# A change to a kernel

A Trainium2 kernel in Tile. Each change is traced through the code before it is run; then its result is given, and at the end why.

## The inputs

From the reference program:

~~~python
D_MODEL = 1024
BATCH = 1
SEQ = 2048
DEPTH = 1
HEAD_DIM = 128
DN_HEADS = D_MODEL // 256
DN_WIDTH = DN_HEADS * HEAD_DIM
CONV_WIDTH = 4
CHUNK = 64
SWA_GROUPS = ((128, 1), (512, 4), (2048, 16))
N_GROUPS = 3
SWA_HEADS = D_MODEL // 256
SWA_WIDTH = SWA_HEADS * HEAD_DIM
ROPE_DIM = HEAD_DIM // 4
ROPE_THETA = 500000.0
N_BRANCHES = 2
EPS = 1e-6
NEG_INF = -1e30
IN_SIZES = (3 * DN_WIDTH, DN_WIDTH, DN_HEADS, DN_HEADS,
            N_GROUPS * SWA_WIDTH, N_GROUPS * SWA_WIDTH, N_GROUPS * SWA_WIDTH, SWA_WIDTH,
            N_BRANCHES * D_MODEL)
IN_COLS = sum(IN_SIZES)
kernel_name = "hybrid_gated_deltanet_dilated_swa_block"
_drawn_inputs = setup_inputs
def setup_inputs(seed: int = 0) -> dict:
    key = jax.random.key(seed)
    ks = jax.random.split(key, 13)
    f32 = jnp.float32
    x = jax.random.normal(ks[0], (BATCH, SEQ, D_MODEL), f32)
    norm_w = 1.0 + 0.02 * jax.random.normal(ks[1], (DEPTH, D_MODEL), f32)
    w_in = jax.random.normal(ks[2], (DEPTH, D_MODEL, IN_COLS), f32) * D_MODEL ** -0.5
    conv_w = jax.random.normal(ks[3], (DEPTH, CONV_WIDTH, 1, 3 * DN_WIDTH), f32) * CONV_WIDTH ** -0.5
    dn_a_log = jnp.log(jax.random.uniform(ks[4], (DEPTH, DN_HEADS), f32, 1.0, 16.0))
    dn_dt_bias = 0.1 * jax.random.normal(ks[5], (DEPTH, DN_HEADS), f32)
    dn_norm_w = 1.0 + 0.02 * jax.random.normal(ks[6], (DEPTH, HEAD_DIM), f32)
    q_norm_w = 1.0 + 0.02 * jax.random.normal(ks[7], (DEPTH, N_GROUPS, HEAD_DIM), f32)
    k_norm_w = 1.0 + 0.02 * jax.random.normal(ks[8], (DEPTH, N_GROUPS, HEAD_DIM), f32)
    w_branch_dn = jax.random.normal(ks[9], (DEPTH, DN_WIDTH, D_MODEL), f32) * DN_WIDTH ** -0.5
    w_branch_swa = jax.random.normal(ks[10], (DEPTH, SWA_WIDTH, D_MODEL), f32) * SWA_WIDTH ** -0.5
    w_out = jax.random.normal(ks[11], (DEPTH, D_MODEL, D_MODEL), f32) * D_MODEL ** -0.5
    return {"x": x, "norm_w": norm_w, "w_in": w_in, "conv_w": conv_w, "dn_a_log": dn_a_log,
            "dn_dt_bias": dn_dt_bias, "dn_norm_w": dn_norm_w, "q_norm_w": q_norm_w, "k_norm_w": k_norm_w,
            "w_branch_dn": w_branch_dn, "w_branch_swa": w_branch_swa, "w_out": w_out}
def setup_inputs(seed=0):
    import zlib
    import numpy as np
    out = dict(_drawn_inputs(seed))
    spreads = {}
    factors = {'norm_w': 5.165,
     'dn_a_log': 3.44,
     'dn_dt_bias': 8.0,
     'dn_norm_w': 8.0,
     'q_norm_w': 8.0,
     'k_norm_w': 8.0}
    for name, (base, spread) in spreads.items():
        noise = np.random.default_rng([zlib.crc32(name.encode()), seed]).standard_normal(out[name].shape)
        drawn = base * np.exp(spread * noise) if base else spread * noise
        out[name] = __import__('jax').numpy.asarray(drawn.astype(out[name].dtype))
    for name, factor in factors.items():
        out[name] = (out[name] * factor).astype(out[name].dtype)
    return out
~~~

## The kernel

This version passes the check below. Parts that the changes do not touch are left out, as marked.

~~~python
import numpy as np
from contextlib import ExitStack
import concourse.bass as bass
from concourse import mybir
F32 = mybir.dt.float32
F32R = mybir.dt.float32r
AF = mybir.ActivationFunctionType
ALU = mybir.AluOpType
PSUM = bass.MemoryType.PSUM
P = 128
T = 2048
D = 1024
KT = D // P
NB = 4
H = 4
# ... lines 16 to 19 left out
RECW = 704
# ... lines 21 to 23 left out
OPS = ("A11", "A12", "A21", "A22", "S1", "S2", "S3", "S4")
SLOT = {"A11": (2, 0), "A12": (2, 1), "A21": (3, 0), "A22": (3, 1), "S1": (0, 0), "S2": (0, 1), "S3": (1, 0), "S4": (1, 1)}
FN = ("B11", "B12", "B21", "B22")
HOME = {"S1": "A11", "S2": "A12", "S3": "A21", "S4": "A22"}
PROD = (("A11", "a", True, "B11"), ("S2", "b", True, "T2"), ("A12", "a", False, "B21"), ("S3", "b", False, "T3"),
        ("S1", "c", True, "T1"), ("A22", "b", False, "T4"), ("S4", "c", False, "B22"))
PROD_I = {p[3]: i for i, p in enumerate(PROD)}
# ... lines 31 to 38 left out
def dr(ap, off, dims):
    return bass.AP(tensor=ap.tensor, offset=ap.offset + off, ap=[list(d) for d in dims])
class Net:
# ... lines 42 to 44 left out
    def scratch(self, name, shape):
        return self.tc.dram_tile(shape, F32, name=name)
    def setup(self):
        tc, nc, ctx, i = self.tc, self.nc, self.ctx, self.i
        self.cp = cp = ctx.enter_context(tc.tile_pool(name="const", bufs=1))
        hp = ctx.enter_context(tc.tile_pool(name="hp", bufs=1))
        self.hh = hp.tile([P, NB, KT, 512], F32R, name="hh")
        self.hl = hp.tile([P, NB, KT, 512], F32R, name="hl")
        self.hhf = self.hh.bitcast(F32)
        self.ident = cp.tile([P, P], F32, name="ident")
# ... lines 55 to 60 left out
        self.gcscr = self.scratch("gcscr", [2 * H * T])
        self.nbscr = self.scratch("nbscr", [H * T])
        self.rec = self.scratch("rec", [16, P, H, RECW])
        self.lscr = self.scratch("lscr", [H * 32, 64, 64])
        self.vscr = self.scratch("vscr", [H * 32, 64, 64])
        self.tscr = self.scratch("tscr", [H * 32, 64, 64])
        self.odn = self.scratch("odn", [T, H * P])
        self.zscr = self.scratch("zscr", [8, P, T])
        self.gscr = self.scratch("gscr", [16, P, T])
        self.qks = [[self.scratch(f"qks{h}{g}", [T, 256]) for g in range(G)] for h in range(H)]
        self.vs = [self.scratch(f"vs{g}", [T, 512]) for g in range(G)]
        self.opd = {(p, op, x): self.scratch(f"opd{p}{op}{x}", [P, 4, 512])
                    for p, op in ((0, "A11"), (0, "A12"), (0, "A21"), (0, "A22"), (1, "A21")) for x in range(2)}
# ... lines 74 to 79 stand in the diff
    def slot(self, op):
        n, h = SLOT[op]
        return tuple(a[:, n, 4 * h:4 * h + 4, :] for a in (self.hh, self.hl))
    def opd_ap(self, p, op, x, j=None):
        if j is None:
            return dr(self.opd[p, op, x], 0, [[2048, P], [512, 4], [1, 512]])
        return dr(self.opd[p, op, x], j * P, [[2048, P], [512, 4], [1, P]])
    def save(self, p, op):
        for x, t in enumerate(self.slot(op)):
            self.nc.sync.dma_start(self.opd_ap(p, op, x), t.bitcast(F32))
    def restore(self, p, op, n, h):
        for x, t in enumerate((self.hh, self.hl)):
            self.nc.sync.dma_start(t[:, n, 4 * h:4 * h + 4, :].bitcast(F32), self.opd_ap(p, op, x))
    def ap_setup(self, ap, up):
# ... lines 94 to 96 left out
        for e in range(2):
            self.ring.append(tuple(self.wp0[2 * e + x] for x in range(2)))
            self.ring.append(tuple(a[:, 3, 0:4, e * 256:(e + 1) * 256] for a in (self.hh, self.hl)))
        self.raw = {}
        self.W = {}
        self.xt, self.xc, self.dg, self.st, self.xs = {}, {}, {}, {}, {}
        self.ones = up.tile([P, P], F32, name="ones", bufs=1)
        self.nw = up.tile([P, KT], F32, name="nw", bufs=1)
        nc.vector.memset(self.ones, 1.0)
    def x_nat(self, m):
        if m < 16:
            self.xt[m] = self.up.tile([P, D], F32, name="xt", bufs=1)
            self.nc.sync.dma_start(self.xt[m], dr(self.i["x"], P * ORDER[m] * D, [[D, P], [1, D]]))
    def x_chan(self, m):
# ... lines 111 to 114 left out
        self.nc.sync.dma_start(t[:, :, :256], dr(self.i["xcol"], P * ORDER[m] * D, [[D, P], [256, 4], [1, 256]]))
        self.xc[m] = t
    def x_part(self, m, half):
        return self.xc[m][:, 2 * half:2 * half + 2, :256].rearrange("p a (b c) -> p a b c", c=P)
    def x_stat(self, m):
        nc = self.nc
        xt = self.xt.pop(m)
        st = self.st[m] = self.up.tile([P, 2], F32, name="xst", bufs=9)
        nc.scalar.activation(xt, xt, AF.Square, accum_out=st[:, 0:1])
        nc.gpsimd.tensor_scalar(out=st[:, 0:1], in0=st[:, 0:1], scalar1=1.0 / D, scalar2=EPS,
                                op0=ALU.mult, op1=ALU.add)
        nc.gpsimd.tensor_tensor(out=st[:, 1:2], in0=st[:, 0:1], in1=self.mhalf[:, 0:1], op=ALU.pow)
    def x_diag(self, m):
        dg = self.dg[m] = self.up.tile([P, P], F32, name="dg", bufs=2)
        self.nc.scalar.activation(dg, self.ident, AF.Identity, scale=self.st.pop(m)[:, 1:2])
    def x_rows(self, m):
        pt = self.ps.tile([P, 512], F32, name="tp", bufs=2)
        self.nc.tensor.matmul(pt[:, :P], self.ones, self.dg.pop(m), start=True, stop=True)
# ... lines 133 to 144 left out
        return self.up.tile([P, 512], F32R, name="hold", bufs=6)
# ... lines 146 to 149 left out
        for half in range(2):
# ... lines 151 to 163 left out
        eng.tensor_tensor(out=l4, in0=self.x_part(m, half), in1=h4.bitcast(F32), op=ALU.subtract)
# ... lines 165 to 167 left out
    def x_sums(self, m, part):
        V = self.nc.vector
# ... lines 170 to 172 left out
        def new(op, x, y, how):
            s = self.xsum[op] = self.held().bitcast(F32).rearrange("p (a b c) -> p a b c", b=2, c=P)
            V.tensor_tensor(out=s, in0=x, in1=y, op=how)
# ... lines 176 to 209 left out
        pr = self.ps.tile([P, 512], F32, name="mm", bufs=4)
        for _ in range(count):
# ... lines 212 to 216 left out
    def w_load(self, u, name):
        kind, g, hs = self.seq[u][1:] if u != "f" else ("v", 2, None)
        i, c = int(name[1]) - 1, int(name[2]) - 1
        raw = self.raw[u, name] = self.ap.tile([P, 4, 264], F32, name="wr", bufs=5)
# ... lines 221 to 227 left out
    def w_sums(self, gi):
        u, i = self.where(gi)
        V, r = self.nc.vector, self.raw
        sub = lambda o, a, b: V.tensor_tensor(out=o[:, :, :256], in0=a[:, :, :256], in1=b[:, :, :256], op=ALU.subtract)
        if i == 1:
            r[u, "T1"] = b11 = r.pop((u, "B11"))
            sub(b11, r[u, "B12"], b11)
            t2 = r[u, "T2"] = self.ap.tile([P, 4, 264], F32, name="wr", bufs=5)
# ... lines 236 to 250 left out
    def w_low(self, gi, eng=None):
# ... lines 252 to 254 left out
        eng = eng or (self.nc.gpsimd if name in ("T2", "T3", "T4") else self.nc.vector)
        eng.tensor_tensor(out=l, in0=self.raw[u, name][:, :, :w], in1=h.bitcast(F32), op=ALU.subtract)
        if u == "f" or name in ("T1", "T3", "T4", "B22"):
            self.raw.pop((u, name))
        if u != "f":
            def park():
                for x, a in enumerate((h, l)):
                    self.nc.sync.dma_start(dr(self.wdr[7 * self.pair[u] + PROD_I[name]][x], 0, [[1024, P], [256, 4], [1, 256]]),
                                           a.bitcast(F32))
# ... lines 264 to 302 left out
    def consume(self, u, tok, c, b, pr, add=None):
        nc, ap = self.nc, self.ap
        p, kind, g, hs = self.seq[u]
# ... lines 306 to 317 left out
        src, wait = pr, 0
        if add is not None:
            nc.vector.tensor_tensor(out=flat, in0=pr, in1=add, op=ALU.add)
            src, wait = flat, 2
# ... lines 322 to 333 left out
        def turn():
            G = nc.gpsimd
            t1 = self.up.tile([P, 4, 2, 16], F32, name="t1", bufs=1)
            t2 = self.up.tile([P, 4, 2, 16], F32, name="t2", bufs=1)
# ... lines 338 to 352 left out
    def evict(self, u, i, b, pr):
        nc, hold = self.nc, self.hold
# ... lines 355 to 357 left out
        elif i in (1, 3):
            n = "u2" if i == 1 else "u3"
            t = hold[n, b] = self.held().bitcast(F32)
            nc.vector.tensor_tensor(out=t, in0=pr, in1=hold["p1", b], op=ALU.add)
# ... lines 362 to 366 left out
    def unit(self, u):
# ... lines 368 to 372 left out
        acc, self.hold = {}, {}
        for i, (op, tgt, first, _) in enumerate(PROD):
            gi = 7 * u + i + (8 if p else 4)
            self.w_ahead(gi + 2)
            if first:
                acc[tgt] = [self.ps.tile([P, 512], F32, name="mm", bufs=4) for _ in range(2)]
            ah, al = self.slot(op)
            wh, wl = self.W.pop(gi)
            for b in range(2):
                pr = acc[tgt][b]
                for jj in range(2):
                    cs = slice((2 * b + jj) * P, (2 * b + jj + 1) * P)
                    o = pr[:, jj * 256:(jj + 1) * 256]
                    for k in range(4):
                        mm = lambda x, y, **kw: nc.tensor.matmul(o, x, y, skip_group_check=True, **kw)
# ... lines 388 to 469 left out
    def first_unit(self, p):
# ... lines 471 to 477 left out
        ms = range(8 * p, 8 * p + 8)
# ... lines 479 to 483 left out
        for n, (m, half) in enumerate(parts):
            t = ORDER[m]
            if half == 0:
                prs[m] = [self.ps.tile([P, 512], F32, name="mm", bufs=4) for _ in range(2)]
            if half and len(ws) < 4:
                ws += [self.W.pop(g0 + j) for j in (2, 3)]
            for c in range(2):
                wh, wl = ws[2 * half + c]
                w = 256 if c else 264
                o = prs[m][c][:, :w]
                _, h, l = self.xs[m][half]
# ... lines 495 to 518 left out
    def a_load(self, a):
        g, u = a["g"], a["i"]
        off, st = ((128 * u, 1), (512 * (u % 4) + u // 4, 4), (u, 16))[g]
# ... lines 522 to 526 left out
    def a_trans(self, a):
        nc = self.nc
        pt = self.ps.tile([P, 512], F32, name="tp", bufs=2)
        for j in range(2):
            nc.tensor.transpose(pt[:, j * P:(j + 1) * P], a["qk"][:, 1 - j, :], self.ident)
        src = pt[:, :256].rearrange("p (a c) -> p a c", c=P)
# ... lines 533 to 539 left out
    def a_score(self, a):
# ... lines 541 to 550 left out
        ol = a["ol"] = sp.tile([P, 130], F32, name="ol", bufs=4)
# ... lines 552 to 557 left out
    def a_ptrans(self, a):
        nc, sp, (lo, hi) = self.nc, self.sp, a["span"]
        pt = self.ps.tile([P, 512], F32, name="tp", bufs=2)
# ... lines 561 to 564 left out
    def a_pv(self, a):
# ... lines 566 to 570 left out
        ol = a["ol"]
        row = G * H * 130
        off, st = ((128 * u, 1), (512 * (u % 4) + u // 4, 4), (u, 16))[g]
# ... lines 574 to 582 left out
    def att_ready(self, u):
        p, kind, g, hs = self.seq[u]
# ... lines 585 to 600 left out
        at = {step - a["at"]: a for a in self.att}
        if -3 in at:
            self.a_load(at[-3])
        for d, fn in ((1, self.a_score), (0, self.a_trans), (2, self.a_ptrans), (3, self.a_pv)):
# ... lines 605 to 608 left out
    def at(self, delay, fn):
        self.ev.append((self.tick + delay, len(self.ev), fn))
    def hook(self):
        self.tick += 1
        while True:
            due = sorted([e for e in self.ev if e[0] <= self.tick], key=lambda e: e[:2])
            if not due:
                return
            self.ev.remove(due[0])
            due[0][2]()
# ... lines 619 to 624 left out
    def c_load(self, u):
        raws = self.craw[u] = []
        for k in (0, 4):
            if u < 2:
                t = self.ap.tile([P, 4, 264], F32, name="wr", bufs=5)
                raw = t.rearrange("p a c -> p (a c)")[:, :512].rearrange("p (a c) -> p a c", c=P)
            else:
                raw = self.rawp.tile([P, 4, P], F32, name="raw")
# ... lines 633 to 636 left out
    def c_part(self, u, j):
        wh, wl = self.c_tile(u)
        self.split(self.craw[u][j], wh[:, 4 * j:4 * j + 4, :], wl[:, 4 * j:4 * j + 4, :], self.nc.gpsimd)
    def cunits(self, fns, pre, tail):
# ... lines 641 to 643 left out
        for u, n in order:
# ... lines 645 to 648 left out
            wh, wl = self.c_tile(u)
            pr = self.ps.tile([P, 512], F32, name="mm", bufs=3)
# ... lines 651 to 665 left out
    def flush(self):
        while self.ev:
            self.hook()
# ... lines 669 to 680 left out
    def ab_math(self):
        nc, i, dp = self.nc, self.i, self.dp
        with self.tc.tile_pool(name="abp", bufs=1) as ap:
            tt = lambda n, w=P: ap.tile([64, w], F32, name=n)
            B, A = tt("B"), tt("A")
            pt = self.ps.tile([P, 512], F32, name="tp", bufs=2)
# ... lines 687 to 694 left out
            V = nc.vector
# ... lines 696 to 738 left out
            pt = self.ps.tile([P, 512], F32, name="tp", bufs=2)
# ... lines 740 to 745 left out
    def conv(self, n, ct, pr, dst, then):
# ... lines 747 to 754 left out
        acc = dp.tile([P, 512], F32, name="acc", bufs=2)
# ... lines 756 to 768 left out
    def recput(self, n, h, col, width, src, parts=P):
# ... lines 770 to 797 left out
    def k_block(self, h, n, pr):
# ... lines 799 to 803 left out
        ss = dp.tile([P, 12], F32, name="ss", bufs=3)
        kd = dp.tile([P, 4, P], F32, name="st4", bufs=2)
        def pe(t0):
            pt = self.ps.tile([P, 512], F32, name="tp", bufs=2)
# ... lines 808 to 816 left out
        def fin():
            cs = slice(h * 16 + n * 4, h * 16 + n * 4 + 4)
# ... lines 819 to 829 left out
    def q_block(self, h, n, pr):
# ... lines 831 to 834 left out
        ss = dp.tile([P, 12], F32, name="ss", bufs=3)
# ... lines 836 to 847 left out
        def pe(t0):
            E = self.E[h, n]
            kqh, kql = kq[t0]
            pt = self.ps.tile([P, 512], F32, name="tp", bufs=2)
# ... lines 852 to 872 left out
        def fin():
            cs = slice(h * 16 + n * 4, h * 16 + n * 4 + 4)
            G = nc.gpsimd
            G.tensor_scalar(out=ss[:, 0:4], in0=ss[:, 0:4], scalar1=4 * EPS, scalar2=None, op0=ALU.add)
            G.tensor_tensor(out=ss[:, 4:8], in0=ss[:, 0:4], in1=self.mhalf[:, 0:4], op=ALU.pow)
            G.tensor_scalar(out=self.cq[:, cs], in0=ss[:, 4:8], scalar1=SCALE, scalar2=None, op0=ALU.mult)
# ... lines 879 to 883 left out
    def v_block(self, h, n, pr):
# ... lines 885 to 890 left out
        def pe():
            pt = self.ps.tile([P, 512], F32, name="tp", bufs=2)
            for t in range(4):
                nc.tensor.transpose(pt[:, t * P:(t + 1) * P], vT[:, t * P:(t + 1) * P], self.ident)
            for t in range(4):
                c = h * 16 + n * 4 + t
                nc.scalar.activation(vs[:, t, :], pt[:, t * P:(t + 1) * P], AF.Identity, scale=self.vss[:, c:c + 1])
            self.recput(n, h, R_VS, P, vs)
        self.at(7, pe)
    def nb_out(self):
        nc = self.nc
        pt = self.ps.tile([P, 512], F32, name="tp", bufs=2)
        nc.tensor.transpose(pt[:64, :P], self.nbr, self.ident)
        t = self.dp.tile([64, P], F32, name="nbt", bufs=1)
        nc.vector.tensor_copy(t, pt[:64, :P])
        nc.sync.dma_start(dr(self.nbscr, 0, [[P, 64], [1, P]]), t)
    def inverse(self, ip, done):
        nc = self.nc
        M = ip.tile([P, 64, 64], F32, name="M", bufs=1)
        Z = ip.tile([P, 4096], F32, name="Z", bufs=1)
        nb = ip.tile([P, 64], F32, name="nb", bufs=1)
        nc.sync.dma_start(nb, dr(self.nbscr, 0, [[64, P], [1, 64]]))
        nc.sync.dma_start(Z, dr(self.lscr, 0, [[4096, P], [1, 4096]]))
        V = nc.vector
        V.tensor_tensor(out=M, in0=Z.rearrange("p (j i) -> p i j", i=64), in1=nb.unsqueeze(2).to_broadcast([P, 64, 64]),
                        op=ALU.mult)
        V.memset(M[:, 0, :], 0.0)
        V.memset(M[:, 0, 0:1], 1.0)
        def row(i):
# ... lines 920 to 927 stand in the diff
            pr = Z[:, :i * i].rearrange("p (c j) -> p c j", j=i)
            V.tensor_tensor(out=pr, in0=M[:, 0:i, 0:i], in1=M[:, i, 0:i].unsqueeze(1).to_broadcast([P, i, i]), op=ALU.mult)
            V.memset(M[:, i, :], 0.0)
            V.memset(M[:, i, i:i + 1], 1.0)
            V.tensor_reduce(out=M[:, 0:i, i:i + 1], in_=pr, axis=mybir.AxisListType.X, op=ALU.add)
            self.at(max(1, round((2 * i * i / 960.0 + 0.5) / 1.3)), lambda: row(i + 1))
        self.at(1, lambda: row(1))
    def scan(self, qp, done):
# ... lines 936 to 945 left out
        def load(t):
            rec[t] = r = qp.tile([P, H, RECW], F32, name="rec", bufs=2)
            src = lambda col, w: dr(self.rec, t * P * H * RECW + col, [[H * RECW, P], [RECW, H], [1, w]])
            nc.sync.dma_start(r[:, :, 0:256], src(0, 256))
            nc.sync.dma_start(r[:, :, R_AT:RECW], src(R_AT, RECW - R_AT))
# ... lines 951 to 956 left out
        def prep(t, half):
# ... lines 958 to 960 left out
            if half == 0:
                pz = self.ps.tile([P, 512], F32, name="sc", bufs=2)
# ... lines 963 to 965 left out
                nb = self.nbr.rearrange("p (h t) -> p h t", t=16)[:, :, t]
                nc.vector.tensor_tensor(out=z[64:P], in0=pz[64:P, 0:256].rearrange("p (h c) -> p h c", c=64),
                                        in1=nb[64:P].unsqueeze(2).to_broadcast([64, H, 64]), op=ALU.mult)
            else:
                pz = self.ps.tile([P, 512], F32, name="sc", bufs=2)
# ... lines 971 to 973 left out
                nc.scalar.activation(v[0:64, :, 64:P], pz[0:64, 0:256].rearrange("p (h c) -> p h c", c=64), AF.Copy)
        def stage(t, g, st, x):
            hs = (2 * g, 2 * g + 1)
            r = rec[t]
            cc = lambda a, h: a[:, h * 16 + t:h * 16 + t + 1]
            sl = lambda j, o=0: slice(o + j * P, o + j * P + P)
            if st == 0:
                p1 = self.ps.tile([P, 512], F32, name="sc", bufs=2)
# ... lines 982 to 992 left out
            elif st == 1:
                p2 = x["p2"] = self.ps.tile([P, 512], F32, name="tp", bufs=2)
# ... lines 995 to 998 left out
            elif st == 2:
# ... lines 1000 to 1002 left out
                for j, h in enumerate(hs):
                    nc.vector.scalar_tensor_tensor(out=S[h], in0=S[h], scalar=cc(self.eglb, h), in1=p4[:, sl(j)],
                                                   op0=ALU.mult, op1=ALU.add)
                for j, h in enumerate(hs):
                    nc.tensor.matmul(x["p2"][:, sl(j, 256)], r[:, h, R_AT:R_AT + P], x["vn"][:, sl(j)],
                                     start=True, stop=True)
                o = x["qs"]
                nc.vector.tensor_tensor(out=o, in0=x["p2"][:, 256:512], in1=o, op=ALU.add)
                os = qp.tile([P, 256], F32, name="os", bufs=2)
                ss = qp.tile([P, 8], F32, name="oss", bufs=2)
                for j, h in enumerate(hs):
                    nc.scalar.activation(os[:, sl(j)], o[:, sl(j)], AF.Square, accum_out=ss[:, j:j + 1])
                G = nc.gpsimd
                cqv = self.cq.rearrange("p (h t) -> p h t", t=16)[:, 2 * g:2 * g + 2, t]
                G.tensor_tensor(out=ss[:, 2:4], in0=cqv, in1=cqv, op=ALU.mult)
                G.tensor_tensor(out=ss[:, 2:4], in0=ss[:, 2:4], in1=ss[:, 0:2], op=ALU.mult)
                G.tensor_scalar(out=ss[:, 2:4], in0=ss[:, 2:4], scalar1=1.0 / P, scalar2=EPS, op0=ALU.mult, op1=ALU.add)
                G.tensor_tensor(out=ss[:, 4:6], in0=ss[:, 2:4], in1=self.mhalf[:, 0:2], op=ALU.pow)
                G.tensor_tensor(out=ss[:, 6:8], in0=ss[:, 4:6], in1=cqv, op=ALU.mult)
                for j, h in enumerate(hs):
                    nc.vector.tensor_scalar(out=os[:, sl(j)], in0=o[:, sl(j)], scalar1=ss[:, 6 + j:7 + j], scalar2=None,
                                            op0=ALU.mult)
                nc.sync.dma_start(dr(self.odn, t * P * 512 + g * 256, [[512, P], [1, 256]]), os)
# ... lines 1026 to 1028 left out
        def go(t, st):
# ... lines 1030 to 1033 left out
            if st == 2:
                rec.pop(t)
# ... lines 1036 to 1045 left out
    def z_block(self, i, n, pr):
        nc = self.nc
        t = self.gp.tile([P, 512], F32, name="gt", bufs=2)
        nc.scalar.activation(t, pr, AF.Tanh, scale=0.5)
        nc.vector.scalar_tensor_tensor(out=t, in0=t, scalar=1.0, in1=pr, op0=ALU.add, op1=ALU.mult)
        nc.sync.dma_start(dr(self.zscr, i * P * T + n * 512, [[T, P], [1, 512]]), t)
    def g_block(self, i, n, pr):
        nc = self.nc
# ... lines 1054 to 1082 stand in the diff
        self.nc.gpsimd.memset(self.mone, -1.0)
        self.comb_load(0)
        self.at(8, lambda: self.combine(0))
    def comb_load(self, t):
        oc = self.oc = self.cb.tile([P, G, H, 130], F32, name="oc", bufs=2)
        self.nc.sync.dma_start(oc.rearrange("p g h c -> p (g h c)"),
                               dr(self.oscr, t * P * G * H * 130, [[G * H * 130, P], [1, G * H * 130]]))
    def combine(self, t):
        nc, cb, V = self.nc, self.cb, self.nc.gpsimd
# ... lines 1092 to 1094 left out
        sm = cb.tile([P, 4, 12], F32, name="cs", bufs=2)
# ... lines 1096 to 1099 left out
        V.tensor_tensor(out=e, in0=mn.unsqueeze(1).to_broadcast([P, G, H]), in1=nm, op=ALU.subtract)
# ... lines 1101 to 1110 left out
        def add(g):
            o = oc[:, 0, :, 0:P]
            V.tensor_tensor(out=o, in0=o, in1=oc[:, g, :, 0:P], op=ALU.add)
            if g == 2:
                nc.sync.dma_start(dr(self.osd, t * P * 512, [[512, P], [P, H], [1, P]]), o)
        self.at(1, share)
        for g in range(G):
            self.at(3 + g, lambda g=g: weigh(g))
        for g in (1, 2):
# ... lines 1120 to 1185 stand in the diff
        tile_ = dict(reuse_waits="tile")
        pool = lambda st, name, side="left": st.enter_context(tc.tile_pool(name=name, bufs=1, side=side, **tile_))
        self.setup()
        E = mybir.EngineType
        pinned = lambda sync: tc.manual_schedule(engines={E.PE, E.Activation, E.DVE, E.Pool} | ({E.SP} if sync else set()))
        sws, ast, xst, ust = ExitStack(), ExitStack(), ExitStack(), ExitStack()
        psa = ExitStack()
        self.ps = psa.enter_context(tc.tile_pool(name="psa", bufs=1, space=PSUM, **tile_))
# ... lines 1194 to 1198 left out
        self.pair = list(range(8)) + [order0.index(o) for o in order1]
# ... lines 1200 to 1204 left out
        w0 = self.ctx.enter_context(tc.tile_pool(name="w0", bufs=1, **tile_))
        self.wp0 = [w0.tile([P, 4, 264], F32R, name=f"w0{j}", bufs=1) for j in range(4)]
# ... lines 1207 to 1209 left out
        self.xp = pool(xst, "xp", "right")
        self.f_start(pinned)
        with pinned(False):
            self.first_unit(0)
            self.flush()
        xst.close()
        self.up_setup(up)
        self.sp_setup(pool(sws, "sp", "right"))
        with pinned(False):
# ... lines 1219 to 1227 left out
                self.att_ready(u)
            self.att_on = False
            self.flush()
        ust.close()
        ast.close()
        psa.close()
# ... lines 1234 to 1247 stand in the diff
                self.hook()
            sws.close()
            self.dp = pool(dst, "dp", "right")
            pin.enter_context(pinned(False))
            self.E = {}
            self.e_chain(0, 7, wait=10)
        def start_inverse():
            self.nb_out()
            pin.close()
            ipin.enter_context(tc.manual_schedule(engines={E.Activation, E.Pool}))
            dst.close()
            self.comb_setup(pool(bst, "cb"))
            self.inverse(pool(ist, "ip", "right"), start_scan)
        def start_scan():
            ipin.close()
            ist.close()
# ... lines 1264 to 1274 stand in the diff
            for _ in range(n):
                if pieces:
                    ahead.append(self.w_fin(*pieces.pop()))
                    if len(ahead) > keep:
                        self.w_split(*ahead.pop(0))
            while ahead and (not pieces or keep == 0):
                self.w_split(*ahead.pop(0))
        def tail():
            for j in range(8):
                self.at(j + 1, lambda j=j: take(2, 3 if j < 7 else 0))
        zu = [partial(self.z_block, j) for j in range(8)]
        gu = [partial(self.g_block, j) for j in range(16)]
        du = [partial(f, h) for h in range(H) for f in (self.k_block, self.q_block, self.v_block)]
        self.cunits(zu[:3] + du + zu[3:] + gu, {3: open_dn, 15: lambda: self.at(9, start_inverse)}, tail)
# ... lines 1289 to 1315 stand in the diff
    cur = np.where(o[None, :] <= o[:, None], 0.0, NEG)
    mask = np.concatenate([cur, np.where(o[None, :] >= o[:, None], 0.0, NEG), cur], axis=1).astype(np.float32)
    inv = np.float32(500000.0) ** (-np.arange(0, 32, 2, dtype=np.float32) / np.float32(32))
    pos = np.arange(T, dtype=np.float32).reshape(16, P).T
    ang = (pos[:, :, None] * inv.astype(np.float32)).astype(np.float64)
    c, s = np.cos(ang), np.sin(ang)
    rope = np.repeat(np.concatenate([c, s], axis=2).astype(np.float32)[:, :, None, :], 2, axis=2)
    cmask = np.where(o[None, :] >= o[:, None], 0.0, NEG).astype(np.float32)
    return {"cmask": cmask, "ident": ident, "mask": mask, "rope": rope}
_INS = ["x", "norm_w", "w_in", "conv_w", "dn_a_log", "dn_dt_bias", "dn_norm_w", "q_norm_w", "k_norm_w",
        "w_branch_dn", "w_branch_swa", "w_out"]
def kernel(**inputs):
# ... lines 1328 to 1332 left out
    data.update(consts())
    data["xcol"] = np.ascontiguousarray(data["x"].reshape(16, P, KT, P).transpose(0, 3, 2, 1)).reshape(T, D)
    data["nwc"] = np.ascontiguousarray(data["norm_w"].reshape(KT, P).T)
# ... lines 1336 to 1339 left out
    out = nc.dram_tensor("out_0_dram", (1, T, D), F32, kind="ExternalOutput").ap()
    with tile.TileContext(nc) as tc:
        with ExitStack() as ctx:
# ... lines 1343 to 1345 left out
~~~

## The check

Each version is built for the chip and then run in the instruction-level simulator with its race detector on. The run must end, and the outputs must be finite and agree with the reference within bounds. A version can fail by a data race, a semaphore race, a deadlock, NaN or inf, wrong values, a read of memory that it has not written, or a refusal by the build. The simulator fills memory that was never written with NaN and refuses most reads of bytes that still belong to an earlier tile. Tile gives a tile its slot at its first write; tiles of one tag take their slots in the order in which the code first writes them, while other ready work may be reordered; a deadlock over slots is found when the kernel is built.

## Change 1, to the kernel above

~~~diff
--- before.py
+++ after.py
@@ -74,6 +74,8 @@
         self.wdr = [[self.scratch(f"wdr{j}{x}", [P, 1024]) for x in range(2)] for j in range(56)]
         self.oscr = self.scratch("oscr", [T, G, H, 130])
         self.osd = self.scratch("osd", [T, H * P])
+        self.mscr = self.scratch("mscr", [8, P, 8, 256])
+        self.wpk = {(n, x): self.scratch(f"wpk{n}{x}", [P, 4, 512]) for n in ("T1", "T4") for x in range(2)}
     def split(self, raw, h, l, eng):
         self.nc.scalar.activation(h, raw, AF.Copy)
         eng.tensor_tensor(out=l, in0=raw, in1=h.bitcast(F32), op=ALU.subtract)
@@ -920,8 +922,8 @@
             if i == 64:
                 nc.sync.dma_start(dr(self.vscr, 0, [[4096, P], [1, 4096]]), M.rearrange("p c i -> p (c i)"))
                 zt = Z.rearrange("p (i c) -> p i c", c=64)
-                nc.scalar.activation(zt[:, 0:32, :], M.rearrange("p c i -> p i c")[:, 0:32, :], AF.Copy)
-                V.tensor_copy(zt[:, 32:64, :], M.rearrange("p c i -> p i c")[:, 32:64, :])
+                for r in (slice(0, 32), slice(32, 64)):
+                    V.tensor_copy(zt[:, r, :], M.rearrange("p c i -> p i c")[:, r, :])
                 nc.sync.dma_start(dr(self.tscr, 0, [[4096, P], [1, 4096]]), Z)
                 done()
                 return
@@ -1054,29 +1056,63 @@
         t = self.gp.tile([P, 512], F32, name="gt", bufs=2)
         nc.scalar.activation(t, pr, AF.Tanh, scale=0.5)
         nc.sync.dma_start(dr(self.gscr, i * P * T + n * 512, [[T, P], [1, 512]]), t)
-    def fin_setup(self, fp):
+    def fin_setup(self, op, fp):
         nc, i = self.nc, self.i
         self.fp = fp
         self.dnw = fp.tile([P, 1], F32, name="dnw", bufs=1)
         nc.sync.dma_start(self.dnw, dr(i["dn_norm_w"], 0, [[1, P], [1, 1]]))
-        nc.vector.tensor_scalar(out=self.dnw, in0=self.dnw, scalar1=0.5, scalar2=None, op0=ALU.mult)
-        half = lambda a, j: a[:, 2 * j:2 * j + 2].rearrange("p n k c -> p (n k c)").rearrange("p (k c) -> p k c", c=D)
-        self.wbh, self.wbl = half(self.hh, 0), half(self.hl, 0)
-        self.woh, self.wol = half(self.hh, 1), half(self.hl, 1)
-    def w_fin(self, which, k0, m):
+        nc.vector.tensor_scalar(out=self.dnw, in0=self.dnw, scalar1=0.25, scalar2=None, op0=ALU.mult)
+        self.oh0, self.ol0 = (op.tile([P, KT, 256], F32R, name=n, bufs=1) for n in ("oh", "ol2"))
+        self.wbh, self.wbl = (a[:, 0:2].rearrange("p n k c -> p (n k c)").rearrange("p (m k c) -> p m k c", k=KT, c=P)
+                              for a in (self.hh, self.hl))
+        self.W = {n: tuple(a[:, s, 4 * h:4 * h + 4, :] for a in (self.hh, self.hl))
+                  for n, (s, h) in (("B11", (2, 0)), ("B21", (2, 1)), ("T3", (3, 0)), ("B22", (3, 1)),
+                                    ("T1", (0, 0)), ("T4", (0, 1)))}
+    def w_fin(self, k0, m):
         nc, i = self.nc, self.i
         raw = self.fp.tile([P, 4, P], F32, name="raw2", bufs=3) if k0 else self.rawp.tile([P, 4, P], F32, name="raw")
-        src = (i["w_branch_dn"] if k0 == 0 else i["w_branch_swa"]) if which == 0 else i["w_out"]
-        off = 0 if which == 0 else k0 * P * D
-        nc.sync.dma_start(raw, dr(src, off + m * P, [[D, P], [P * D, 4], [1, P]]))
-        return which, k0, m, raw
-    def w_split(self, which, k0, m, raw):
-        nc = self.nc
-        h, l = ((self.wbh, self.wbl), (self.woh, self.wol))[which]
-        hv, lv = h[:, k0:k0 + 4, m * P:(m + 1) * P], l[:, k0:k0 + 4, m * P:(m + 1) * P]
-        nc.scalar.activation(hv, raw, AF.Copy)
-        eng = nc.gpsimd if (k0 and m % 2) else nc.vector
-        eng.tensor_tensor(out=lv, in0=raw, in1=hv.bitcast(F32), op=ALU.subtract)
+        nc.sync.dma_start(raw, dr(i["w_branch_swa"] if k0 else i["w_branch_dn"], m * P, [[D, P], [P * D, 4], [1, P]]))
+        return k0, m, raw
+    def w_split(self, k0, m, raw):
+        self.split(raw, self.wbh[:, m, k0:k0 + 4, :], self.wbl[:, m, k0:k0 + 4, :],
+                   self.nc.gpsimd if (k0 and m % 2) else self.nc.vector)
+    def wo_chunk(self, c):
+        nc, V = self.nc, self.nc.vector
+        cs = slice(c * P, (c + 1) * P)
+        r = {}
+        for n in FN:
+            r[n] = self.rawp.tile([P, 4, P], F32, name="raw") if n[2] == "1" else self.fp.tile([P, 4, P], F32, name="raw2", bufs=3)
+            off = (int(n[1]) - 1) * 512 * D + (int(n[2]) - 1) * 512 + c * P
+            nc.sync.dma_start(r[n], dr(self.i["w_out"], off, [[D, P], [P * D, 4], [1, P]]))
+        def put(n, raw, eng):
+            self.split(raw, *(a[:, :, cs] for a in self.W[n]), eng)
+        def park(n, raw, eng):
+            h, l = (self.lp.tile([P, 4, P], F32R, name=x, bufs=1) for x in ("th", "tl"))
+            self.split(raw, h, l, eng)
+            for x, a in enumerate((h, l)):
+                nc.sync.dma_start(dr(self.wpk[n, x], c * P, [[2048, P], [512, 4], [1, P]]), a.bitcast(F32))
+        def sub(o, a, b):
+            V.tensor_tensor(out=o, in0=a, in1=b, op=ALU.subtract)
+        def first():
+            put("B11", r["B11"], V)
+            put("B22", r["B22"], nc.gpsimd)
+        def second():
+            sub(r["B11"], r["B12"], r["B11"])
+            t2 = r["T2"] = self.fp.tile([P, 4, P], F32, name="raw2", bufs=3)
+            sub(t2, r["B22"], r["B11"])
+            sub(r["B12"], r["B22"], r["B12"])
+        def fourth():
+            put("B21", r["B21"], V)
+            put("T3", r["B12"], nc.gpsimd)
+        def fifth():
+            sub(r["B21"], r["T2"], r["B21"])
+            put("T2", r["T2"], V)
+        for d, fn in ((6, first), (8, second), (10, lambda: park("T1", r["B11"], V)), (12, fourth), (14, fifth),
+                      (16, lambda: park("T4", r["B21"], nc.gpsimd))):
+            self.at(d, fn)
+    def fetch(self, n):
+        for x, a in enumerate(self.W[n]):
+            self.nc.sync.dma_start(a.bitcast(F32).rearrange("p k c -> p (k c)"), dr(self.wpk[n, x], 0, [[2048, P], [1, 2048]]))
     def comb_setup(self, cb):
         self.cb = cb
         self.mone = cb.tile([P, 4], F32, name="mone", bufs=1)
@@ -1120,66 +1156,144 @@
             self.at(4 + g, lambda g=g: add(g))
         if t < 15:
             self.at(15, lambda: self.combine(t + 1))
-    def o_load(self, t, x):
+    def o_load(self, t):
         nc, fp = self.nc, self.fp
-        od = fp.tile([P, H, P], F32, name="od", bufs=2)
-        nc.sync.dma_start(od.rearrange("p h c -> p (h c)"), dr(self.odn, t * P * 512, [[512, P], [1, 512]]))
-        os = fp.tile([P, H, P], F32, name="osw", bufs=2)
-        nc.sync.dma_start(os.rearrange("p h c -> p (h c)"), dr(self.osd, t * P * 512, [[512, P], [1, 512]]))
-        x[t] = (od, os)
-    def o_prep(self, t, b, x, oh, ol):
-        nc, fp = self.nc, self.fp
-        z = fp.tile([P, H, P], F32, name="z", bufs=2)
-        nc.sync.dma_start(z, dr(self.zscr, b * 4 * P * T + t * P, [[T, P], [P * T, 4], [1, P]]))
+        self.o = getattr(self, "o", {})
+        od, os = (fp.tile([P, H, P], F32, name=n, bufs=2) for n in ("od", "osw"))
+        for a, src in ((od, self.odn), (os, self.osd)):
+            nc.sync.dma_start(a.rearrange("p h c -> p (h c)"), dr(src, t * P * 512, [[512, P], [1, 512]]))
+        self.o[t] = od, os
+    def o_tiles(self, nb, b):
+        if nb % 2:
+            return tuple(self.wp0[2 * x + b][:, :, :256] for x in range(2))
+        return tuple(a[:, 4 * b:4 * b + 4, :] for a in (self.oh0, self.ol0))
+    def z_load(self, t, b):
+        z = self.z[t, b] = self.fp.tile([P, H, P], F32, name="z", bufs=2)
+        self.nc.sync.dma_start(z, dr(self.zscr, b * 4 * P * T + t * P, [[T, P], [P * T, 4], [1, P]]))
+    def o_prep(self, t, b):
+        nc = self.nc
+        z = self.z.pop((t, b))
         pt = self.ps.tile([P, 512], F32, name="tp", bufs=2)
         for h in range(H):
-            nc.tensor.transpose(pt[:, h * P:(h + 1) * P], x[t][b][:, h, :], self.ident)
+            nc.tensor.transpose(pt[:, h * P:(h + 1) * P], self.o[t][b][:, h, :], self.ident)
         nc.vector.scalar_tensor_tensor(out=z, in0=pt.rearrange("p (h c) -> p h c", c=P),
-                                       scalar=(0.5 if b else self.dnw), in1=z, op0=ALU.mult, op1=ALU.mult)
-        hv, lv = oh[:, b * 4:b * 4 + 4, (t % 2) * P:(t % 2) * P + P], ol[:, b * 4:b * 4 + 4, (t % 2) * P:(t % 2) * P + P]
+                                       scalar=(0.25 if b else self.dnw), in1=z, op0=ALU.mult, op1=ALU.mult)
+        hv, lv = (a[:, :, (t % 2) * P:(t % 2) * P + P] for a in self.o_tiles(t // 2, b))
         nc.scalar.activation(hv, z, AF.Copy)
         nc.gpsimd.tensor_tensor(out=lv, in0=z, in1=hv.bitcast(F32), op=ALU.subtract)
-    def fin_y(self, nb, m, oh, ol, mh, ml):
-        nc, fp = self.nc, self.fp
-        gt = fp.tile([P, 2, 256], F32, name="gt4", bufs=3)
-        nc.sync.dma_start(gt, dr(self.gscr, m * P * T + nb * 256, [[T, P], [8 * P * T, 2], [1, 256]]))
+    def o_plan(self, nb, d):
+        self.z = getattr(self, "z", {})
+        for j, (t, b) in enumerate(((2 * nb, 0), (2 * nb, 1), (2 * nb + 1, 0), (2 * nb + 1, 1))):
+            self.at(max(1, d + 3 * j - 4), lambda t=t, b=b: self.z_load(t, b))
+            self.at(d + 3 * j, lambda t=t, b=b: self.o_prep(t, b))
+            if b and nb < 7:
+                self.at(d + 3 * j + 1, lambda t=t: self.o_load(t + 2))
+    def g_load(self, i):
+        if i < 64:
+            nb, m = divmod(i, 8)
+            gt = self.gt[i] = self.lp.tile([P, 2, 256], F32, name="gt4", bufs=4)
+            self.nc.sync.dma_start(gt, dr(self.gscr, m * P * T + nb * 256, [[T, P], [8 * P * T, 2], [1, 256]]))
+    def fin_y(self, nb, m):
+        nc = self.nc
+        self.g_load(8 * nb + m + 2)
+        gt = self.gt.pop(8 * nb + m)
         pr = self.ps.tile([P, 512], F32, name="mm", bufs=3)
-        ms = slice(m * P, (m + 1) * P)
         for b in range(2):
             o = pr[:, b * 256:(b + 1) * 256]
-            for k in range(b * 4, b * 4 + 4):
-                nc.tensor.matmul(o, self.wbh[:, k, ms], oh[:, k, :], start=(k == b * 4), stop=False)
-                nc.tensor.matmul(o, self.wbh[:, k, ms], ol[:, k, :], start=False, stop=False)
-                nc.tensor.matmul(o, self.wbl[:, k, ms], oh[:, k, :], start=False, stop=(k == b * 4 + 3))
+            oh, ol = self.o_tiles(nb, b)
+            for k in range(4):
+                wh, wl = self.wbh[:, m, 4 * b + k, :], self.wbl[:, m, 4 * b + k, :]
+                nc.tensor.matmul(o, wh, oh[:, k, :], start=(k == 0), stop=False)
+                nc.tensor.matmul(o, wh, ol[:, k, :], start=False, stop=False)
+                nc.tensor.matmul(o, wl, oh[:, k, :], start=False, stop=(k == 3))
             self.hook()
         nc.vector.scalar_tensor_tensor(out=gt, in0=gt, scalar=1.0, in1=pr.rearrange("p (b c) -> p b c", c=256),
                                        op0=ALU.add, op1=ALU.mult)
         nc.gpsimd.tensor_tensor(out=gt[:, 0, :], in0=gt[:, 0, :], in1=gt[:, 1, :], op=ALU.add)
-        nc.scalar.activation(mh[:, m, :], gt[:, 0, :], AF.Copy)
-        nc.gpsimd.tensor_tensor(out=ml[:, m, :], in0=gt[:, 0, :], in1=mh[:, m, :].bitcast(F32), op=ALU.subtract)
-    def fin_out(self, t, half, mh, ml):
-        nc, lp = self.nc, self.lp
-        xt = lp.tile([P, 512], F32, name="xo", bufs=2)
-        nc.sync.dma_start(xt, dr(self.i["x"], t * P * D + half * 512, [[D, P], [1, 512]]))
-        pr = self.ps.tile([P, 512], F32, name="mm", bufs=3)
-        cs, hs = slice((t % 2) * P, (t % 2) * P + P), slice(half * 512, half * 512 + 512)
-        for k in range(KT):
-            nc.tensor.matmul(pr, mh[:, k, cs], self.woh[:, k, hs], start=(k == 0), stop=False)
-            nc.tensor.matmul(pr, mh[:, k, cs], self.wol[:, k, hs], start=False, stop=False)
-            nc.tensor.matmul(pr, ml[:, k, cs], self.woh[:, k, hs], start=False, stop=(k == KT - 1))
-            if k % 2:
-                self.hook()
-        ot = lp.tile([P, 512], F32, name="ot", bufs=2)
-        nc.vector.scalar_tensor_tensor(out=ot, in0=pr, scalar=0.5, in1=xt, op0=ALU.mult, op1=ALU.add)
-        nc.sync.dma_start(dr(self.out, t * P * D + half * 512, [[D, P], [1, 512]]), ot)
-    def o_start(self, nb, x, d=0):
-        oh = self.fp.tile([P, KT, 256], F32R, name="oh", bufs=1)
-        ol = self.fp.tile([P, KT, 256], F32R, name="ol2", bufs=1)
-        for j, (t, b) in enumerate(((2 * nb, 0), (2 * nb, 1), (2 * nb + 1, 0), (2 * nb + 1, 1))):
-            self.at(d + 2 * j, lambda t=t, b=b: self.o_prep(t, b, x, oh, ol))
-        if d == 0:
-            self.hook()
-        return oh, ol
+        nc.sync.dma_start(dr(self.mscr, nb * P * 2048 + m * 256, [[2048, P], [1, 256]]), gt[:, 0, :])
+    def m_load(self, g):
+        if g < 8:
+            mt = self.mt[g] = (self.lp if g % 2 == 0 else self.p2).tile([P, KT, 256], F32, name="mt", bufs=1)
+            self.nc.sync.dma_start(mt, dr(self.mscr, g * P * 2048, [[2048, P], [256, 8], [1, 256]]))
+    def m_slot(self, q):
+        j = q % 12
+        if j < 4:
+            f = (a.rearrange("p k c -> p (k c)")[:, j * 512:(j + 1) * 512] for a in (self.oh0, self.ol0))
+        else:
+            f = (a[:, 1, j - 4, :] for a in (self.hh, self.hl))
+        return tuple(a.rearrange("p (k c) -> p k c", c=P) for a in f)
+    def m_op(self, q):
+        nc, V, ss = self.nc, self.nc.vector, self.ss
+        g, i = divmod(q, 7)
+        if g > 7:
+            return
+        mt = self.mt[g]
+        part = {f"A{t + 1}{k + 1}": mt[:, 4 * k:4 * k + 4, t * P:(t + 1) * P] for t in range(2) for k in range(2)}
+        name = PROD[i][0]
+        def new(n, a, b, how):
+            ss[n] = self.rawp.tile([P, 4, P], F32, name="raw")
+            V.tensor_tensor(out=ss[n], in0=a, in1=b, op=how)
+        self.split(part[name] if name in part else ss[name], *self.m_slot(q), V if name in part else nc.gpsimd)
+        if i == 0:
+            new("S1", part["A21"], part["A22"], ALU.add)
+            new("S2", ss["S1"], part["A11"], ALU.subtract)
+            if g:
+                self.m_load(g + 1)
+        elif i == 2:
+            new("S3", part["A11"], part["A21"], ALU.subtract)
+        elif i == 4:
+            new("S4", part["A12"], ss["S2"], ALU.subtract)
+    def group(self, g):
+        nc, V, p2 = self.nc, self.nc.vector, self.p2
+        acc, hold, xo = {}, {}, {}
+        def x_load(t, c):
+            xo[t, c] = p2.tile([P, 512], F32, name="xo", bufs=4)
+            nc.sync.dma_start(xo[t, c], dr(self.i["x"], (2 * g + t) * P * D + c * 512, [[D, P], [1, 512]]))
+        def keep(n, pr, add=None):
+            t = hold[n] = p2.tile([P, 512], F32, name="hold", bufs=5)
+            if add is None:
+                nc.scalar.activation(t, pr, AF.Copy)
+            else:
+                V.tensor_tensor(out=t, in0=pr, in1=add, op=ALU.add)
+        def plus(n, t, c):
+            nc.gpsimd.tensor_tensor(out=hold[n], in0=hold[n], in1=xo.pop((t, c)), op=ALU.add)
+        def result(t, c, pr, add):
+            V.tensor_tensor(out=add, in0=pr, in1=add, op=ALU.add)
+            nc.sync.dma_start(dr(self.out, (2 * g + t) * P * D + c * 512, [[D, P], [1, 512]]), add)
+        for t, c in ((0, 0), (0, 1), (1, 1), (1, 0)):
+            x_load(t, c)
+        for i, (_, tgt, first, wn) in enumerate(PROD):
+            q = 7 * g + i
+            self.at(1, lambda q=q: self.m_op(q + 4))
+            if first:
+                acc[tgt] = self.ps.tile([P, 512], F32, name="mm", bufs=3)
+            pr = acc[tgt]
+            ah, al = self.m_slot(q)
+            wh, wl = self.W[wn]
+            for k in range(4):
+                mm = lambda x, y, **kw: nc.tensor.matmul(pr, x, y, **kw)
+                mm(ah[:, k, :], wh[:, k, :], start=first and k == 0, stop=False, skip_group_check=True)
+                mm(ah[:, k, :], wl[:, k, :], start=False, stop=False, skip_group_check=True)
+                mm(al[:, k, :], wh[:, k, :], start=False, stop=(k == 3), skip_group_check=True)
+                if k % 2:
+                    self.hook()
+            if i == 0:
+                keep("p1", pr)
+            elif i == 1:
+                keep("u2", pr, hold["p1"])
+                plus("u2", 0, 1)
+            elif i == 2:
+                result(0, 0, pr, xo.pop((0, 0)))
+            elif i == 3:
+                keep("u3", pr, hold["p1"])
+                plus("u3", 1, 1)
+                plus("p1", 1, 0)
+            elif i == 4:
+                result(1, 1, pr, hold["u3"])
+            elif i == 5:
+                result(1, 0, pr, hold["p1"])
+            else:
+                result(0, 1, pr, hold["u2"])
     def run(self):
         from functools import partial
         tc = self.tc
@@ -1234,14 +1348,13 @@
         pst = ExitStack()
         self.ps = self.ctx.enter_context(tc.tile_pool(name="ps", bufs=2, space=PSUM, **tile_))
         self.scb = 2
-        cst, bst, dst, ist, qst, fst = (ExitStack() for _ in range(6))
+        cst, bst, dst, ist, qst, fst, ost, lst, p2st = (ExitStack() for _ in range(9))
         self.rawp = self.ctx.enter_context(tc.tile_pool(name="rawp", bufs=3, **tile_))
         sm = pool(cst, "sm")
         self.gp = pool(cst, "gp")
         self.dn_setup(sm, self.gp)
         self.att_background()
         self.at(2, self.ab_math)
-        xo = {}
         pin, ipin = ExitStack(), ExitStack()
         def open_dn():
             while self.att:
@@ -1264,11 +1377,11 @@
             self.scan(pool(qst, "qp", "right"), start_fin)
         def start_fin():
             qst.close()
-            self.fin_setup(pool(fst, "fp", "right"))
-            self.o_load(0, xo)
-            self.at(8, lambda: self.o_load(1, xo))
-            self.at(12, lambda: xo.update(o0=self.o_start(0, xo)))
-        pieces = [(0, k0, m) for m in range(8) for k0 in (0, 4)] + [(1, k0, m) for m in range(8) for k0 in (0, 4)]
+            self.fin_setup(pool(ost, "op", "right"), pool(fst, "fp", "right"))
+            self.o_load(0)
+            self.o_load(1)
+            self.o_plan(0, 8)
+        pieces = [(k0, m) for m in range(8) for k0 in (0, 4)]
         pieces.reverse()
         ahead = []
         def take(n, keep=3):
@@ -1289,27 +1402,34 @@
         self.flush()
         bst.close()
         cst.close()
-        self.lp = pool(fst, "lp")
-        oh, ol = xo["o0"]
-        nbk = T // 256
-        for nb in range(nbk):
-            mh = self.lp.tile([P, KT, 256], F32R, name="mh", bufs=1)
-            ml = self.lp.tile([P, KT, 256], F32R, name="ml", bufs=1)
-            if nb + 1 < nbk:
-                d = 0 if nb else 8
-                self.at(4 + d, lambda: self.o_load(2 * nb + 2, xo))
-                self.at(10 + d, lambda: self.o_load(2 * nb + 3, xo))
+        self.lp = pool(lst, "lp")
+        self.W["T2"] = tuple(self.lp.tile([P, 4, 512], F32R, name=n, bufs=1) for n in ("t2h", "t2l"))
+        self.gt, self.mt, self.ss = {}, {}, {}
+        self.g_load(0)
+        self.g_load(1)
+        for nb in range(8):
+            if nb < 7:
+                self.o_plan(nb + 1, 4)
+            if nb in (0, 2, 4, 5):
+                self.wo_chunk((0, 2, 4, 5).index(nb))
+            if nb == 6:
+                self.at(8, lambda: self.m_load(0))
             for m in range(8):
-                self.fin_y(nb, m, oh, ol, mh, ml)
-                take((3, 3, 3, 3, 2, 2, 0, 0)[m])
-            if nb + 1 < nbk:
-                oh, ol = self.o_start(nb + 1, xo, 0 if nb else 6)
-            for t in (2 * nb, 2 * nb + 1):
-                for half in range(2):
-                    take(8)
-                    self.fin_out(t, half, mh, ml)
-            self.flush()
+                self.fin_y(nb, m)
+                if nb == 7 and m in (1, 3):
+                    self.fetch("T1" if m == 1 else "T4")
+                if nb == 7 and m < 4:
+                    self.at(3, lambda m=m: self.m_op(m))
+        self.flush()
         fst.close()
+        self.p2 = pool(p2st, "p2", "right")
+        self.m_load(1)
+        for g in range(8):
+            self.group(g)
+        self.flush()
+        p2st.close()
+        lst.close()
+        ost.close()
 def consts():
     ident = np.eye(P, dtype=np.float32)
     o = np.arange(P)
~~~

### Trace

1. Hunks in order.
 - New DRAM scratch: `mscr` [8,P,8,256] and `wpk` for T1 and T4.
 - `inverse`: the copy into `zt` becomes two Vector copies.
 - `fin_setup`: pool `op` with `oh`/`ol2`, a new `wbh` view, and `self.W` over hh/hl slots. The factor 0.5 becomes 0.25.
 - `w_fin`/`w_split` cover only the branch weights. `wo_chunk`, `park` and `fetch` build the w_out operands.
 - `o_load`, `o_tiles`, `z_load`, `o_prep`, `o_plan`: double-buffered branch inputs in `oh0` and `wp0`.
 - `g_load` and `fin_y`: tag `gt4` (4 bufs); the mixed result goes to `mscr`.
 - `m_load`, `m_slot`, `m_op`, `group`: a seven-product scheme for the output projection, with tags `mt`, `hold`, `xo`, `raw` and PSUM `mm`.
 - `run`: pools `op`, `lp`, `p2` and the new loops.

2. `inverse`: does the Scalar half's removal leave part of Z stale? The slices 0:32 and 32:64 cover all 64 rows. `tensor_copy` with a permuted source is the form already used there, and both halves are written before the `tscr` store. Closed.

3. Scaling: tanh forms need 0.5 for silu and 0.5 for the gate. Earlier, `o_prep` held the first and `scalar=0.5` in `fin_out` the second. Now `0.25 if b else self.dnw` holds both, with dnw scaled by 0.25. The residual x is added unscaled in `plus` and `result`. Consistent.

4. Branch weights: `wbh` is n=0:2, 8192 elements viewed as m=8, k=8, c=128. `w_split` writes `[:, m, k0:k0+4, :]`, and `fin_y` reads `[:, m, 4*b+k, :]`. There are 16 pieces; `take(2,...)` runs 8 times, the last with keep 0, so all are split before `fin_y`. Closed.

5. Branch inputs: at nb=0, `o_plan(1,4)` preps tile (2,0) at tick 4, (2,1) at 7, (3,0) at 10 and (3,1) at 13. It writes `wp0` while `fin_y(0)` reads `oh0`. The loads for t+2 come one tick after the second prep of t, so two `od` slots suffice. At nb=7 the reads are from `wp0`, so `oh0` is free for `m_op(0..3)`. Names exist before use: `o_plan(0,8)` sets `self.z`, and `o_load` sets `self.o`.

6. `gt4`: `g_load(0)` and `g_load(1)` precede the loop, and `fin_y` loads i+2 before popping i, so at most three are loaded with four slots. The store to `mscr` at m*256 with row 2048 matches `m_load`'s [[2048,P],[256,8],[1,256]]. At nb=6 `m_load(0)` fires at +8, long after nb=0 wrote it.

7. `wo_chunk` slots: B11 and B21 take two of three `raw`; B12, B22 and T2 take three `raw2`. Events end at +16, and one nb has 16 hooks, so chunks at nb=4 and 5 do not interleave. `put("B22")` at +6 precedes only reads of r["B22"]. `second` overwrites B11 with T1 after B11 was split. `park` stores T1 and T4 by column chunk; the last store is issued at nb=5. `fetch("T1")` after m=1 overwrites `wbh` m=0,1 (the first 2048 elements); T4 after m=3 overwrites m=2,3. Those columns are done at nb=7, and Tile orders the write after the matmuls' reads.

8. Ring: `m_slot` has 12 places. `m_op(q+4)` writes ahead of q, and places 4 to 11 are hh n=1, first written from `group(0)` on, after all `fin_y`. Sums: S1, S2, S3 take three `raw` slots; S4 takes a slot freed by a split that precedes it, S3's in `m_op(3)` or S1's in `m_op(4)`. `m_op(6)` reads S4 before the next group's third sum. No cycle there. `mt` for g=2 reuses the lp slot of g=0, whose last read is `m_op(5)`; `m_load(2)` is issued in `m_op(7)`. Closed.

9. PSUM: targets a, b and c take the three `mm` slots, one bank each, with one start per bank. Vector reads b after products 1 and 3 while the group is open. The Trainium skill's PSUM page allows a synchronised read of a partial sum, and Tile orders same-bank accesses of two engines.

10. Arithmetic of the products. Left side from `m_op`: S1=A21+A22, S2=S1−A11, S3=A11−A21, S4=A12−S2. Right side from `second`: T1=B12−B11, T2=B22−T1, T3=B22−B12. From `fifth`: `sub(r["B21"], r["T2"], r["B21"])`, and `sub` computes a−b, so the parked T4 is T2−B21.
 - C11 = A11·B11 + A12·B21, plus x(0,0). Right.
 - C12: c = S1·T1 + S4·B22, plus u2. Right.
 - C22: u3 + S1·T1. Right.
 - C21: b = S2·T2 + S3·T3 + A22·T4, plus p1.
 Expanding: p1 + S2·T2 + S3·T3 = A21·B11 + A22·T2. Adding A22·T4 has to leave A21·B11 + A22·B21, so T4 would have to be B21−T2. With T2−B21 the sum is A21·B11 + 2·A22·T2 − A22·B21.

11. Is the sign turned elsewhere? `park` only splits and stores; `fetch` copies back; `m_op` splits A22 as `part["A22"]` unchanged; the matmul adds; `result(1, 0, pr, hold["p1"])` adds. Nothing negates. The error is 2·A22·(T2−B21), of the projection's own size, in the second token tile of all 8 groups, columns 0 to 511. It is finite and occurs on every schedule.

12. Space in the group phase, in bytes per partition: hp 131072, w0 16896, rawp 6144, op 16384, lp 36864, p2 26624; 233984 in all, above 229376 if every lp tag stays reserved. Of lp, `gt4`, `th` and `tl` (12288) are finished by then, so live tiles come to 221696 plus constants. The Trainium skill does not say which count the builder enforces. A refusal is therefore a real possibility, though not one that a printed line settles.

13. Weighing: the buffers, events and DRAM round trips close. The reversed T4 subtraction is certain on every schedule and is closed by no line. The space refusal would come earlier but hangs on the allocator's accounting. The forecast is wrong values in C21, with a build refusal as the second possibility.

Verdict before the run: it gives wrong values (chance of passing: 2 in 100).

### Result

The version was refused by the build.

~~~text
ValueError: Not enough space for pool "p2" with 26 kb per partition, max_allocated=0 in MemoryType.SB. There was 19.3125 kb per partition left
  Pool allocated at kernel.py:1301
  line 1462, in kernel: with ExitStack() as ctx:
~~~

## Trying a fix

Step 12 weighed this: `p2` asks for 26 KB against 19.3125 left, while `lp` still reserves 12 KB for finished `gt4`, `th` and `tl`. A shorter-lived pool can hold those tags. Step 10's reversed `T4` subtraction would fail next, so it is mended too.

~~~diff
--- before.py
+++ after.py
@@ -1088,5 +1088,5 @@
             self.split(raw, *(a[:, :, cs] for a in self.W[n]), eng)
         def park(n, raw, eng):
-            h, l = (self.lp.tile([P, 4, P], F32R, name=x, bufs=1) for x in ("th", "tl"))
+            h, l = (self.yp.tile([P, 4, P], F32R, name=x, bufs=1) for x in ("th", "tl"))
             self.split(raw, h, l, eng)
             for x, a in enumerate((h, l)):
@@ -1106,5 +1106,5 @@
             put("T3", r["B12"], nc.gpsimd)
         def fifth():
-            sub(r["B21"], r["T2"], r["B21"])
+            sub(r["B21"], r["B21"], r["T2"])
             put("T2", r["T2"], V)
         for d, fn in ((6, first), (8, second), (10, lambda: park("T1", r["B11"], V)), (12, fourth), (14, fifth),
@@ -1192,5 +1192,5 @@
         if i < 64:
             nb, m = divmod(i, 8)
-            gt = self.gt[i] = self.lp.tile([P, 2, 256], F32, name="gt4", bufs=4)
+            gt = self.gt[i] = self.yp.tile([P, 2, 256], F32, name="gt4", bufs=4)
             self.nc.sync.dma_start(gt, dr(self.gscr, m * P * T + nb * 256, [[T, P], [8 * P * T, 2], [1, 256]]))
     def fin_y(self, nb, m):
@@ -1349,5 +1349,5 @@
         self.ps = self.ctx.enter_context(tc.tile_pool(name="ps", bufs=2, space=PSUM, **tile_))
         self.scb = 2
-        cst, bst, dst, ist, qst, fst, ost, lst, p2st = (ExitStack() for _ in range(9))
+        cst, bst, dst, ist, qst, fst, ost, lst, yst, p2st = (ExitStack() for _ in range(10))
         self.rawp = self.ctx.enter_context(tc.tile_pool(name="rawp", bufs=3, **tile_))
         sm = pool(cst, "sm")
@@ -1404,4 +1404,5 @@
         cst.close()
         self.lp = pool(lst, "lp")
+        self.yp = pool(yst, "yp")
         self.W["T2"] = tuple(self.lp.tile([P, 4, 512], F32R, name=n, bufs=1) for n in ("t2h", "t2l"))
         self.gt, self.mt, self.ss = {}, {}, {}
@@ -1423,4 +1424,5 @@
         self.flush()
         fst.close()
+        yst.close()
         self.p2 = pool(p2st, "p2", "right")
         self.m_load(1)
~~~

Closing `yp` leaves 31.3125 KB for the 26 KB pool, and the branch phase holds the same bytes as before. `yp` is above `lp` on the left, so the stack order holds. C21 now adds A22·(B21−T2), as it must. The new risk is a slot deadlock or a race that the refusal hid; the recounted rings show none, so a pass is likely. Chance of passing: 83 in 100.

The patched version passed the check.

The pass confirms that the pools fit and the outputs agree; the patched version was not run on a chip. No run tested the `yp` hunks or the `sub` hunk alone. The patch cures the faults for the check and gives up no part of the change. The code shows another place: `fp` also closes before `p2`. By the arithmetic, moving `gt4` alone frees 8192 bytes where 6848 were missing. `fp` opens earlier, though, while the pools of `bst` and `cst` are still open, and their full sizes rest on left-out lines, so it is not shown that `fp` would have the room there.

## Why change 1 failed

A pool keeps the room of all its tags until it closes. The builder's message applies that rule when it refuses "p2" at its whole size. Before the change, `lp` was opened on `fst` beside the pool "fp", and no printed pool was opened after it, so its finished tags blocked nothing.

The second fault follows from the sums of the seven products: the term added to C21 must be A22·(B21−T2). The pass bears out the mended order of operands, but the reversed one was never run by itself.

The printed pools other than `p2` and the constants sum to 207360 bytes; with the 19776 left the builder's limit is at least 227136. The Trainium skill's SBUF page gives about 208 KiB usable, which takes a 16 KiB DMA-descriptor scratch off the 224 KiB.

On a chip. The build refuses this version, so no program exists and nothing reaches a chip.

The trace in hindsight. Step 12 went wrong in its last part. Its sum, 233984 bytes, recounts correctly and already exceeds 229376 without the constants. It then subtracted 12288 because "`gt4`, `th` and `tl` (12288) are finished by then", as if finished tiles gave space back to another pool. Without `offset=`, only tiles of one tag share slots, inside their own pool, and `lst.close()` follows `p2st.close()`. Its claim that no printed line settles the matter was therefore too weak. Its limit of 229376 is not shown to be false.

Step 13 said rightly that a refusal would come earlier, but it ranked the refusal second because it relied on that part of step 12. Steps 10 and 11 hold by the algebra. The patched version mends that subtraction as well, but no run took the reversed one through the simulator, so its wrong values were not observed.

To carry over. When a change opens a new pool while older pools stay open, add the full tag sizes of every pool not yet closed at that line, finished tiles included. Where the sum does not fit, a tag whose last use lies before the new pool can move to a pool that closes first, if that pool has room for it from the moment it opens.
